# Memory-token sum of squares given its own scratch halves and semaphores, and head-norm squares queued one step earlier

A Trainium2 kernel in raw Bass, reviewed for correctness before it was run.

## The reference

~~~python
import jax, jax.numpy as jnp
from jax import lax
import numpy as np
D_MODEL = 1024
BATCH = 1
SEQ = 512
DEPTH = 2
DEC_BATCH = 1
DEC_SEQ = 64
PAST_LEN = 256
CHUNK = 64
N_A = DEPTH // 2
N_B = DEPTH - N_A
POOL_WINDOWS = (2, 4, 8, 16)
POOL_GROUPS = len(POOL_WINDOWS)
POOL_WIDTH = D_MODEL // 2
POOL_GROUP_DIM = POOL_WIDTH // POOL_GROUPS
POOL_HIST = max(POOL_WINDOWS) - 1
FOX_HEAD_DIM = 64
FOX_WIDTH = D_MODEL // 2
FOX_HEADS = FOX_WIDTH // FOX_HEAD_DIM
MEM_TOKENS = 256
MEM_HEADS = 4
MEM_WIDTH = D_MODEL // 2
MEM_HEAD_DIM = MEM_WIDTH // MEM_HEADS
MIX_WIDTH = POOL_WIDTH + MEM_WIDTH
D_FF = ((8 * D_MODEL // 3 + 255) // 256) * 256
Q_BLOCK = 128
EPS = 1e-6
FORGET_BIAS_INIT = 3.0
FOX_SCALE = FOX_HEAD_DIM ** -0.5
MEM_SCALE = MEM_HEAD_DIM ** -0.5
kernel_name = 'yoco_pool_fox_stream_step'
def rmsnorm(x, g):
    xf = x.astype(jnp.float32)
    y = xf * lax.rsqrt(jnp.mean(xf * xf, axis=-1, keepdims=True) + EPS)
    return (y * g.astype(jnp.float32)).astype(x.dtype)
def pool_mix(u, hist, pos0, w_pool, scale):
    B, L, P = u.shape
    up = jnp.concatenate([hist.astype(u.dtype), u], axis=1).astype(jnp.float32)
    c = jnp.concatenate([jnp.zeros((B, 1, P), jnp.float32), jnp.cumsum(up, axis=1)], axis=1)
    end = c[:, POOL_HIST + 1:]
    pos = pos0 + jnp.arange(L)
    means = []
    for g, w in enumerate(POOL_WINDOWS):
        sl = slice(g * POOL_GROUP_DIM, (g + 1) * POOL_GROUP_DIM)
        start = c[:, POOL_HIST + 1 - w:POOL_HIST + 1 - w + L, sl]
        cnt = jnp.minimum(pos + 1, w).astype(jnp.float32)[None, :, None]
        means.append((end[..., sl] - start) / cnt)
    d = (jnp.concatenate(means, axis=-1) - up[:, POOL_HIST:]).reshape(B, L, POOL_GROUPS, POOL_GROUP_DIM)
    y = jnp.einsum('blgc,gcd->blgd', d, w_pool.astype(jnp.float32)).reshape(B, L, P)
    return (y * scale.astype(jnp.float32)).astype(u.dtype)
def mem_kv(mem, g_mem, w_mem_kv, k_norm_mem):
    B, M, _ = mem.shape
    kv = rmsnorm(mem, g_mem) @ w_mem_kv
    k = rmsnorm(kv[..., :MEM_WIDTH].reshape(B, M, MEM_HEADS, MEM_HEAD_DIM), k_norm_mem)
    v = kv[..., MEM_WIDTH:].reshape(B, M, MEM_HEADS, MEM_HEAD_DIM)
    return k, v
def mem_attend(q, k, v):
    s = jnp.einsum('blhd,bmhd->bhlm', q, k).astype(jnp.float32) * MEM_SCALE
    p = jax.nn.softmax(s, axis=-1).astype(v.dtype)
    return jnp.einsum('bhlm,bmhd->blhd', p, v)
def shared_kv(x, g_kv, w_kv, k_norm_fox, b_f):
    B, L, _ = x.shape
    z = rmsnorm(x, g_kv) @ w_kv
    k = rmsnorm(z[..., :FOX_WIDTH].reshape(B, L, FOX_HEADS, FOX_HEAD_DIM), k_norm_fox)
    v = z[..., FOX_WIDTH:2 * FOX_WIDTH].reshape(B, L, FOX_HEADS, FOX_HEAD_DIM)
    logf = jax.nn.log_sigmoid(z[..., 2 * FOX_WIDTH:].astype(jnp.float32) + b_f.astype(jnp.float32))
    return k, v, logf
def fox_attention(q, k, v, Fq, Fk, q_off):
    B, Lq, H, Dh = q.shape
    kpos = jnp.arange(k.shape[1])
    Fk_t = jnp.swapaxes(Fk, 1, 2)[:, :, None, :]
    def block(args):
        qb, fqb, qpos = args
        s = jnp.einsum('bqhd,bkhd->bhqk', qb, k).astype(jnp.float32) * FOX_SCALE
        s = s + jnp.swapaxes(fqb, 1, 2)[..., None] - Fk_t
        s = jnp.where(kpos[None, :] <= qpos[:, None], s, -jnp.inf)
        p = jax.nn.softmax(s, axis=-1).astype(v.dtype)
        return jnp.einsum('bhqk,bkhd->bqhd', p, v)
    qpos = q_off + jnp.arange(Lq)
    if Lq <= Q_BLOCK:
        return block((q, Fq, qpos))
    nb = Lq // Q_BLOCK
    qs = jnp.swapaxes(q.reshape(B, nb, Q_BLOCK, H, Dh), 0, 1)
    fs = jnp.swapaxes(Fq.reshape(B, nb, Q_BLOCK, H), 0, 1)
    out = lax.map(block, (qs, fs, qpos.reshape(nb, Q_BLOCK)))
    return jnp.swapaxes(out, 0, 1).reshape(B, Lq, H, Dh)
def swiglu(x, g, w_gu, w_down):
    gu = rmsnorm(x, g) @ w_gu
    return (jax.nn.silu(gu[..., :D_FF]) * gu[..., D_FF:]) @ w_down
def trunk(x, pos0, pool_hist, fox_past, mem_k, mem_v, g_mix, w_in, w_out, q_norm_mem,
          w_pool, pool_scale, q_norm_fox, g_kv, w_kv, k_norm_fox, b_f, g_ffn, w_gu, w_down):
    B, L, _ = x.shape
    pool_states = []
    fox_new = None
    for i in range(DEPTH):
        z = rmsnorm(x, g_mix[i]) @ w_in[i]
        qm = rmsnorm(z[..., MIX_WIDTH - MEM_WIDTH:].reshape(B, L, MEM_HEADS, MEM_HEAD_DIM), q_norm_mem[i])
        om = mem_attend(qm, mem_k[i].astype(x.dtype), mem_v[i].astype(x.dtype)).reshape(B, L, MEM_WIDTH)
        if i < N_A:
            u = z[..., :POOL_WIDTH]
            op = pool_mix(u, pool_hist[i], pos0, w_pool[i], pool_scale[i])
            pool_states.append(jnp.concatenate([pool_hist[i].astype(u.dtype), u], axis=1)[:, -POOL_HIST:])
        else:
            if i == N_A:
                k_new, v_new, lf_new = shared_kv(x, g_kv, w_kv, k_norm_fox, b_f)
                fox_new = (k_new, v_new, lf_new)
                if fox_past is None:
                    k_all, v_all, lf_all = k_new, v_new, lf_new
                else:
                    k_all = jnp.concatenate([fox_past[0].astype(k_new.dtype), k_new], axis=1)
                    v_all = jnp.concatenate([fox_past[1].astype(v_new.dtype), v_new], axis=1)
                    lf_all = jnp.concatenate([fox_past[2].astype(jnp.float32), lf_new], axis=1)
                F_all = jnp.cumsum(lf_all, axis=1)
                Fq = F_all[:, -L:]
                q_off = k_all.shape[1] - L
            qf = rmsnorm(z[..., :FOX_WIDTH].reshape(B, L, FOX_HEADS, FOX_HEAD_DIM), q_norm_fox[i - N_A])
            op = fox_attention(qf, k_all, v_all, Fq, F_all, q_off).reshape(B, L, FOX_WIDTH)
        x = x + jnp.concatenate([op, om], axis=-1) @ w_out[i]
        x = x + swiglu(x, g_ffn[i], w_gu[i], w_down[i])
    return x, jnp.stack(pool_states), fox_new
def setup_inputs(seed: int = 0) -> dict:
    key = jax.random.key(seed)
    ks = iter(jax.random.split(key, 40))
    D = D_MODEL
    def nrm(shape, scale=1.0):
        return scale * jax.random.normal(next(ks), shape, jnp.float32)
    def gain(shape):
        return 1.0 + nrm(shape, 0.05)
    inp = {}
    inp['x_prompt'] = nrm((BATCH, SEQ, D))
    inp['x_sample'] = nrm((DEC_BATCH, DEC_SEQ, D))
    inp['state_pool'] = nrm((N_A, DEC_BATCH, POOL_HIST, POOL_WIDTH))
    inp['cache_fox_k'] = nrm((DEC_BATCH, PAST_LEN, FOX_HEADS, FOX_HEAD_DIM))
    inp['cache_fox_v'] = nrm((DEC_BATCH, PAST_LEN, FOX_HEADS, FOX_HEAD_DIM))
    inp['cache_fox_logf'] = jax.nn.log_sigmoid(FORGET_BIAS_INIT + nrm((DEC_BATCH, PAST_LEN, FOX_HEADS)))
    inp['cache_mem_k'] = nrm((DEPTH, DEC_BATCH, MEM_TOKENS, MEM_HEADS, MEM_HEAD_DIM))
    inp['cache_mem_v'] = nrm((DEPTH, DEC_BATCH, MEM_TOKENS, MEM_HEADS, MEM_HEAD_DIM))
    inp['mem_prompt'] = nrm((BATCH, MEM_TOKENS, D))
    inp['g_mix'] = gain((DEPTH, D))
    inp['w_in'] = nrm((DEPTH, D, MIX_WIDTH), D ** -0.5)
    inp['w_out'] = nrm((DEPTH, MIX_WIDTH, D), MIX_WIDTH ** -0.5)
    inp['q_norm_mem'] = gain((DEPTH, MEM_HEAD_DIM))
    inp['g_mem'] = gain((DEPTH, D))
    inp['w_mem_kv'] = nrm((DEPTH, D, 2 * MEM_WIDTH), D ** -0.5)
    inp['k_norm_mem'] = gain((DEPTH, MEM_HEAD_DIM))
    inp['w_pool'] = nrm((N_A, POOL_GROUPS, POOL_GROUP_DIM, POOL_GROUP_DIM), POOL_GROUP_DIM ** -0.5)
    inp['pool_scale'] = 1.0 + nrm((N_A, POOL_WIDTH), 0.1)
    inp['q_norm_fox'] = gain((N_B, FOX_HEAD_DIM))
    inp['g_kv'] = gain((D,))
    inp['w_kv'] = nrm((D, 2 * FOX_WIDTH + FOX_HEADS), D ** -0.5)
    inp['k_norm_fox'] = gain((FOX_HEAD_DIM,))
    inp['b_f'] = FORGET_BIAS_INIT + nrm((FOX_HEADS,), 0.1)
    inp['g_ffn'] = gain((DEPTH, D))
    inp['w_gu'] = nrm((DEPTH, D, 2 * D_FF), D ** -0.5)
    inp['w_down'] = nrm((DEPTH, D_FF, D), D_FF ** -0.5)
    return inp
def reference(x_prompt, x_sample, state_pool, cache_fox_k, cache_fox_v, cache_fox_logf,
              cache_mem_k, cache_mem_v, mem_prompt, g_mix, w_in, w_out, q_norm_mem, g_mem,
              w_mem_kv, k_norm_mem, w_pool, pool_scale, q_norm_fox, g_kv, w_kv, k_norm_fox,
              b_f, g_ffn, w_gu, w_down):
    mks, mvs = [], []
    for i in range(DEPTH):
        mk, mv = mem_kv(mem_prompt, g_mem[i], w_mem_kv[i], k_norm_mem[i])
        mks.append(mk)
        mvs.append(mv)
    mem_k_prompt = jnp.stack(mks)
    mem_v_prompt = jnp.stack(mvs)
    pool_hist0 = jnp.zeros((N_A, x_prompt.shape[0], POOL_HIST, POOL_WIDTH), x_prompt.dtype)
    y_prompt, pool_state_prompt, fox_p = trunk(
        x_prompt, 0, pool_hist0, None, mem_k_prompt, mem_v_prompt, g_mix, w_in, w_out,
        q_norm_mem, w_pool, pool_scale, q_norm_fox, g_kv, w_kv, k_norm_fox, b_f, g_ffn, w_gu, w_down)
    y_sample, pool_state_sample, fox_s = trunk(
        x_sample, PAST_LEN, state_pool, (cache_fox_k, cache_fox_v, cache_fox_logf),
        cache_mem_k, cache_mem_v, g_mix, w_in, w_out, q_norm_mem, w_pool, pool_scale,
        q_norm_fox, g_kv, w_kv, k_norm_fox, b_f, g_ffn, w_gu, w_down)
    fox_k_prompt, fox_v_prompt, fox_logf_prompt = fox_p
    fox_k_sample, fox_v_sample, fox_logf_sample = fox_s
    return (y_prompt, y_sample, pool_state_prompt, fox_k_prompt, fox_v_prompt, fox_logf_prompt,
            mem_k_prompt, mem_v_prompt, pool_state_sample, fox_k_sample, fox_v_sample, fox_logf_sample)
_drawn_inputs = setup_inputs
def setup_inputs(seed=0):
    import zlib
    import numpy as np
    out = dict(_drawn_inputs(seed))
    spreads = {}
    factors = {'cache_fox_logf': 7.337, 'q_norm_mem': 8.0, 'q_norm_fox': 7.929}
    for name, (base, spread) in spreads.items():
        noise = np.random.default_rng([zlib.crc32(name.encode()), seed]).standard_normal(out[name].shape)
        drawn = base * np.exp(spread * noise) if base else spread * noise
        out[name] = __import__('jax').numpy.asarray(drawn.astype(out[name].dtype))
    for name, factor in factors.items():
        out[name] = (out[name] * factor).astype(out[name].dtype)
    return out
~~~

## The kernel before

This version passed the check below.

Parts that the change does not touch are left out, as marked.

~~~python
from contextlib import ExitStack
import numpy as np
import concourse.bass as bass
from concourse import mybir
F32 = mybir.dt.float32
F32R = mybir.dt.float32r
BF16 = mybir.dt.bfloat16
ACT = mybir.ActivationFunctionType
ALU = mybir.AluOpType
AX = mybir.AxisListType
P = 128
EPS = 1e-6
WINDOWS = (2, 4, 8, 16)
NEG = -1.0e38
RAW_SLOTS = 4
SPLIT_SLOTS = 2
def at(base, per=0, i=0):
    if isinstance(i, int) or per == 0:
        return base + (per * i if per else 0)
    return i * per + base
class Step:
    def __init__(self, kind=None, p=None, g=None, view=None, ncol=None, moving=None, evac=None, c=None,
# ... lines 23 to 46 left out
        self.o = o
        self.jobs = jobs
        self.ys = ys
        self.y = y
# ... lines 51 to 67 left out
def encoder_kernel(nc, ins, outs):
    x_prompt, x_sample = ins["x_prompt"], ins["x_sample"]
    D = x_prompt.shape[2]
    L = x_prompt.shape[1]
    LS = x_sample.shape[1]
    T = L + LS
    KC = D // P
    DEPTH = ins["w_in"].shape[0]
    FF = ins["w_down"].shape[1]
    FC = FF // P
    MT_TOK = ins["mem_prompt"].shape[1]
    MK = MT_TOK // P
    HIST = ins["state_pool"].shape[2]
    PAST = ins["cache_fox_k"].shape[1]
    PK = PAST // P
    FH = ins["cache_fox_k"].shape[2]
    FD = ins["cache_fox_k"].shape[3]
    W2 = D // 2
    HC = W2 // P
    HALF = T // 2
    TT = L // P
    NT = TT + 1
    assert L % P == 0 and LS == 64 and DEPTH == 2 and HC == 4 and FD == 64 and FC % 2 == 0
    assert TT == 4 and MK == 2 and PK == 2 and HALF <= 512
    SUB = [(FC + 3 - s) // 4 for s in range(4)]
    SUB0 = [sum(SUB[:s]) for s in range(4)]
    assert sum(SUB) == FC and max(SUB) <= KC
    steps = []
    count = {"panel": 0, "acc": 0, "job": 0, "sq": 0, "x": 0, "xs": 0, "ys": 0, "unit": 0,
             "normed": 0, "load": 0, "store": 0, "zero": 0, "win": 0, "r": 0, "silu": 0, "h": 0, "rm": 0, "sqh": 0, "pool": 0}
    panel_shape = []
    units_before, jobs_before, sq_before, sq_of_norm, rows_by_unit = {}, {}, {}, {}, {}
    branch_acc = {}
    def take(what, n=1):
        count[what] += n
        if what == "job":
            for m in range(count["job"] - n, count["job"]):
                units_before[m] = count["unit"]
        return count[what] - n
    def add(kind, **f):
        s = Step(kind=kind, **f)
        steps.append(s)
        return s
    def panel(view, nk, ncol=P):
        p = take("panel")
        panel_shape.append((nk, ncol))
        return p
    def group(view, ncol, moving, evac, **f):
        p = panel(view, KC, ncol)
        g = take("acc")
        add("group", p=p, g=g, view=view, ncol=ncol, moving=moving, **f)
        add("evac", p=p, g=g, evac=evac, **f)
        return g
    def square(buf, c, g, width):
        h = take("sqh") if g is not None else None
        return add("square", s=take("sq"), buf=buf, c=c, g=g, width=width, m=count["job"], h=h).s
    def norm(s, buf, c, gain, width, block):
        n = add("norm", s=s, m=take("job"), n=take("normed"), buf=buf, c=c, gain=gain,
                width=width, block=block, layer=layer).n
        sq_of_norm[n] = s
        return n
    def turn(name, **f):
        return add("turn", name=name, m=take("job"), **f).m
    def store(name, **f):
        return add("store", name=name, o=take("store"), **f).o
    def resid(layer, which, nsub, pbase):
        f = dict(layer=layer, which=which, nsub=nsub, p=pbase, g=take("acc", KC), o=count["store"],
                 final=layer == DEPTH - 1 and which == "down", body=4 if nsub == 1 else 2)
        if f["final"]:
            f.update(m=take("job", KC))
        else:
            f.update(xs=take("xs", KC), s=take("sq", KC), z=take("zero"), rjob=rjob[0])
        add("resid", **f)
    rjob = [0]
    marks = {}
    def colsof(w, n0, n1):
        return lambda: w[:, :, n0:n1]
    w_in = [ins["w_in"][i].rearrange("(k p) n -> p k n", p=P) for i in range(DEPTH)]
    w_out = [ins["w_out"][i].rearrange("(k p) n -> p k n", p=P) for i in range(DEPTH)]
# ... lines 147 to 150 left out
    def attend(layer, branches):
        units = [(kind, h, t) for kind, heads in branches for h in heads for t in range(NT)]
        u0 = take("unit", len(units))
        rows = []
        for n, (kind, h, t) in enumerate(units):
            per = 1 if kind == "mem" else 2
            c = h // per
            if h % per == 0 and t == 0:
                g = take("acc")
                y = take("ys")
            keys = MT_TOK if kind == "mem" else (P * (t + 1) if t < TT else PAST + LS)
            rows_by_unit[u0 + n] = Step(kind="unit", att=kind, u=u0 + n, h=h, t=t, c=c, e=h % per, per=per,
                                        nq=P if t < TT else LS, nk=keys, g=g, y=y, first=n == 0,
                                        last=(h % per == per - 1 and t == NT - 1), layer=layer)
            rows.append(rows_by_unit[u0 + n])
            branch_acc[layer, c + (HC if kind == "mem" else 0)] = g
        jobs_before[u0], sq_before[u0] = count["job"], count["sq"]
        for n in range(len(rows) + 5):
            if n < len(rows):
# ... lines 170 to 176 left out
            if 0 <= n - 4 < len(rows) and rows[n - 4].last:
                add("branch_hi", r=rows[n - 4])
            if 0 <= n - 5 < len(rows) and rows[n - 5].last:
                add("branch_lo", r=rows[n - 5])
    xsq_of = {}
    for layer in range(DEPTH):
        fill, pend = [], []
        def spread(n):
            for _ in range(min(n, len(fill))):
                fill.pop(0)()
        def normed_head(kind, c, g, width, then=None):
            def squares(turn_):
                s = square(kind, c, g, width)
                norms.append(lambda: norm(s, kind, c, kind, width, kind in ("fq", "fk")))
                if then is not None:
                    thens.append(then)
            return squares
        def step_group(n, make):
            before = [z for z in pend if z[0] <= n and z[2] == "sq"][:1]
            for z in before:
                pend.remove(z)
                z[1](n)
            make()
            for z in [z for z in pend if z[0] <= n and z[2] != "sq"]:
                pend.remove(z)
                z[1](n)
            while norms:
                done = norms.pop(0)()
                if thens:
                    f = thens.pop(0)
                    if f is not None:
                        pend.append((n + 1, f(done), "turn"))
        norms, thens = [], []
        if layer == 0:
            for t in range(NT):
                turn("x", t=t)
            turn("vectors")
            for c in range(KC):
                if c in (0, KC // 2):
                    add("first_panel", p=c // (KC // 2))
                add("split_x0", c=c, xs=take("xs"))
            for c in range(KC):
                square("x0", c, None, T)
            xsq_of[0] = count["sq"]
        add("load_mem", layer=layer, p=count["panel"])
        def mem_split(c):
            return lambda: add("mem_split", layer=layer, c=c, s=take("sq"), jobs=marks["memt", layer])
        now = 0
        order = [c for k in range(HC) for c in ((HC - 1 - k, HC + k) if layer == 0 else (HC + k, k))]
        for n, c in enumerate(order):
            kind = "q" if c >= HC else ("u" if layer == 0 else "fq")
            def make(n=n, c=c, kind=kind):
                g = group(colsof(w_in[layer], c * P, (c + 1) * P), P, "x", kind, c=c % HC,
                          first=n == 0, xs=layer * 2 * KC, layer=layer)
                if n == 0:
                    rjob[0] = take("job")
                    steps.insert(len(steps) - 1, Step(kind="r", m=rjob[0], r=take("r"), s=xsq_of[layer], layer=layer))
                    marks["r"] = steps[-2] if layer == 0 else None
                if n == 1:
                    steps[-2].r = marks["r"]
                if kind == "u":
                    def windows(turn_):
                        pn = take("pool")
                        add("windows", c=c, n=pn, g=count["acc"], o=take("win", c + 4))
                        def product_(turn_):
                            add("pool", c=c, m=take("job"), y=take("ys"), n=pn)
                        pend.append((turn_ + 1, product_, "pool"))
                    pend.append((n + 1, windows, "win"))
                else:
                    pend.append((n + 2, normed_head(kind, c % HC, g, T, None), "sq"))
            step_group(now, make)
            now += 1
            if n == 1 and layer == 0:
                marks["hist"] = turn("hist")
            if n == 1:
                for t in range(MK):
                    turn("mem", t=t, layer=layer)
                marks["memt", layer] = count["job"]
                fill += [mem_split(c_) for c_ in range(KC)]
                fill.append(lambda: add("load_caches", layer=layer, m=marks["memt", layer], mh=(layer + 1) * KC))
                fill.append(lambda: add("rm", m=take("job"), r=take("rm")))
                if layer == 1:
                    fill += [lambda c_=c_: add("split_kv", c=c_, ys=take("ys")) for c_ in range(KC)]
            if n >= 1:
                spread(2 if layer == 0 else 3)
        for c in [c_ for k in range(HC) for c_ in (k, HC + k)]:
            kind = "mk" if c < HC else "mv"
            def make(c=c, kind=kind):
                g = group(colsof(w_mem[layer], c * P, (c + 1) * P), P, "m", kind, c=c % HC,
                          first=c == 0, xs=layer * KC, layer=layer)
                if kind == "mk":
                    pend.append((now + 1, normed_head("mk", c, g, MT_TOK,
                                                      lambda n_: lambda turn_: turn("mk", c=c, n=n_, layer=layer)), "sq"))
                else:
                    pend.append((now + 1, lambda turn_: turn("mv", c=c % HC, g=g, layer=layer), "turn"))
            step_group(now, make)
            now += 1
# ... lines 274 to 325 left out
        for n in range(2 * FC):
            panel(None, KC)
        add("up", layer=layer, p=p, g=take("acc", 2 * FC), j=take("h", FC), xs=layer * 2 * KC + KC,
            m=take("job"), r=take("r"), s=count["sq"])
        rjob[0] = count["job"] - 1
        p = count["panel"]
# ... lines 332 to 334 left out
        resid(layer, "down", 4, p)
        xsq_of[layer + 1] = count["sq"]
    NPANEL = count["panel"]
    GATE_STEPS = 8
    F_STEPS = 7
    DVE_CONSTS = 7 + sum(w - 1 for w in WINDOWS)
    base = 16640
    ctx = ExitStack()
    with ctx:
        def place(name, shape, dt, offset):
            return nc.alloc_sbuf_tensor_at(name, shape, dt, offset=offset)
        XB = KC * T * 4
        o_x = base
# ... lines 348 to 354 left out
        X = place("X", [P, KC, T], F32, o_x)
        XH = place("XH", [P, KC, T], F32R, o_xh)
        XL = place("XL", [P, KC, T], F32R, o_xh + XB)
        HH = place("HH", [P, FC, T], F32R, o_hh)
        HL = place("HL", [P, FC, T], F32R, o_hl)
        RAW = place("RAW", [P, RAW_SLOTS, KC, P], F32, o_raw)
        WH = place("WH", [P, SPLIT_SLOTS, KC, P], F32R, o_wh)
        WL = place("WL", [P, SPLIT_SLOTS, KC, P], F32R, o_wl)
        top = [o_e]
        def small(name, shape, dt):
            size = 2 if dt == BF16 else 4
            for n in shape[1:]:
                size *= n
            size = (size + 31) // 32 * 32
            t = place(name, shape, dt, top[0])
            top[0] += size
            assert top[0] <= 229344, name
            return t
        R = small("R", [P, T], F32)
        RM = small("RM", [P, MT_TOK], F32)
        o_sq = top[0]
        SQ = small("SQ", [P, 2, T], F32)
        o_acc = top[0]
        ACC = small("ACC", [P, T], F32)
        TG = small("TG", [P, T], F32)
        TU = small("TU", [P, T], F32)
        TGU = [TG, TU]
        SQH = place("SQH", [P, T], F32R, o_acc)
        SQL = place("SQL", [P, 2, T], F32R, o_sq)
        IDENT = small("IDENT", [P, P], F32)
        ONES = small("ONES", [P, P], F32)
        ONESR = small("ONESR", [P, P], F32R)
        BLK = small("BLK", [P, P], F32R)
        IDB = small("IDB", [P, P], BF16)
        MASK = small("MASK", [P, P], BF16)
        NVEC = 8 * 7 + 4 + HC + 2
        VROW = small("VROW", [NVEC, P], F32)
        VEC = small("VEC", [P, NVEC], F32)
        GQ = small("GQ", [P, 4], F32)
        BF = small("BF", [FH, 1], F32)
        EPSC = small("EPSC", [P, 2], F32)
        INVC = small("INVC", [P, HC, 16], F32)
        STAT = small("STAT", [P, 3, 4], F32)
        FP = small("FP", [96, L + PAST + LS], BF16)
        NFP = small("NFP", [96, L + PAST + LS], BF16)
        CL = small("CL", [P, PK, FH], F32)
        G_MIX, G_FFN, G_KV, G_MEM = 0, 16, 32, 40
        QN_M, KN_M, PSC, QN_F, KN_F = 56, 58, 60, 64, 65
# ... lines 403 to 405 left out
        MB = KC * MT_TOK * 4
        MH = place("MH", [P, KC, MT_TOK], F32R, a0)
        ML = place("ML", [P, KC, MT_TOK], F32R, b0)
        MTR = place("MTR", [P, KC, MT_TOK], F32, a0 + MB)
        MRAW = place("MRAW", [P, MK, D], F32, b0 + MB)
        UW = HIST + L + HIST + LS
        U = place("U", [P, HC, UW], F32, a0 + 2 * MB)
        FQ = place("FQ", [P, HC, T], F32, a0 + 2 * MB)
        o_l3 = a0 + 2 * MB + HC * UW * 4
        L3 = place("L3", [P, NT + PK, 96], F32, o_l3)
        WP = place("WP", [P, HC, P], F32, o_l3)
        TRI = place("TRI", [P, L], F32, o_l3 + (NT + PK) * 96 * 4)
        assert o_l3 + (NT + PK) * 96 * 4 + L * 4 <= o_hl
        ZQ = place("ZQ", [P, HC, T], F32, b0 + 2 * MB)
        o_cfv = b0 + 2 * MB + HC * T * 4
        CFV = place("CFV", [P, PK, W2], F32, o_cfv)
        HRAW = place("HRAW", [HIST, W2], F32, o_cfv)
        SEL = place("SEL", [96, FH, P], BF16, o_cfv + PK * W2 * 4)
        assert o_cfv + PK * W2 * 4 + FH * P * 2 <= o_raw
        PR = place("PR", [P, 3, 512], F32, a0)
        FT = place("FT", [96, L + PAST + LS], F32, a0)
        PT = place("PT", [P, 2, 512], F32, b0)
        STG = [place("STG0", [P, NT, P], F32, b0 + MB + 4096), place("STG1", [P, NT, P], F32, b0 + 4096)]
        CMK = place("CMK", [P, MK, W2], F32, a0 + MB)
        CFK = place("CFK", [P, PK, W2], F32, a0 + MB + 4096)
        PST = place("PST", [HIST, 2, W2], F32, a0 + MB + 4096)
        CMV = place("CMV", [P, MK, W2], F32, b0 + MB)
        XR = place("XR", [P, TT, D], F32, o_hh)
        XRS = place("XRS", [LS, D], F32, o_hl)
        FK = place("FK", [P, HC, T], F32, c0)
        PW = place("PW", [P, 2, UW], F32, o_hl + XB // 2)
        o_vt = c0 + HC * T * 4
        VT = place("VT", [P, NT, W2], F32, o_vt)
        MKTOK = place("MKTOK", [P, MK, W2], F32, o_vt)
        PD = place("PD", [P, 2, T], F32, o_hh + XB // 2)
        o_c1 = o_vt + NT * W2 * 4
        CFKT = place("CFKT", [P, HC, PAST], F32, o_c1)
        MKT = place("MKT", [P, HC, MT_TOK], F32, o_c1 + 4096)
        MV = place("MV", [P, MK, W2], F32, o_c1 + 8192)
        CMKT = place("CMKT", [P, HC, MT_TOK], F32, o_c1 + 12288)
        YST = [place(f"YST{k}", [P, NT, P], F32, c0 + k * NT * P * 4) for k in range(2)]
        assert o_c1 + 16384 <= o_hh
        LG = small("LG", [P, 6, NT, FH], F32)
        ACCP = ctx.enter_context(nc.psum_tensor("ACCP", [P, 2, 2, 512], F32))
        MISC = ctx.enter_context(nc.psum_tensor("MISC", [P, 2, 2, 512], F32))
        def sem(name):
            return ctx.enter_context(nc.semaphore(name))
        raw_loaded = [sem(f"raw_loaded{i}") for i in range(RAW_SLOTS)]
        hi_ready, lo_ready = sem("hi_ready"), sem("lo_ready")
        panel_used, acc_free = sem("panel_used"), sem("acc_free")
        misc_done, misc_free = sem("misc_done"), sem("misc_free")
        sq_ready, sq_free = sem("sq_ready"), sem("sq_free")
        sqh_ready, sql_ready = sem("sqh_ready"), sem("sql_ready")
        half_taken = sem("half_taken")
        xh_ready, xl_ready = sem("xh_ready"), sem("xl_ready")
        yh_ready, yl_ready = sem("yh_ready"), sem("yl_ready")
        mh_ready, ml_ready = sem("mh_ready"), sem("ml_ready")
        r_ready, rm_ready = sem("r_ready"), sem("rm_ready")
        ln_done = sem("ln_done")
        inv_ready, normed = sem("inv_ready"), sem("normed")
        silu_done, h_ready = sem("silu_done"), sem("h_ready")
        hh_ready, hl_ready = sem("hh_ready"), sem("hl_ready")
        scores_ready, max_ready, probs_ready = sem("scores_ready"), sem("max_ready"), sem("probs_ready")
        recip_ready, probs_normed = sem("recip_ready"), sem("probs_normed")
        probs_turned, pt_ready, pv_done = sem("probs_turned"), sem("pt_ready"), sem("pv_done")
        vec_loaded, mem_loaded, xin_loaded = sem("vec_loaded"), sem("mem_loaded"), [sem(f"xin{t}") for t in range(NT)]
        caches_loaded, hist_loaded, wp_loaded = sem("caches_loaded"), sem("hist_loaded"), sem("wp_loaded")
        fox_loaded, clf_loaded = sem("fox_loaded"), sem("clf_loaded")
        mem_stored, misc_stored = sem("mem_stored"), sem("misc_stored")
        fk_stored = [sem(f"fk_stored{k}") for k in range(2)]
        y_stored = [sem(f"y_stored{k}") for k in range(2)]
        y_last_stored = sem("y_last_stored")
# ... lines 478 to 486 left out
        def halves(w):
            return [(0, w)] if w <= 512 and w != T else [(0, HALF), (HALF, T)]
        def moving_of(kind):
            return {"x": (XH, XL, xl_ready, T), "y": (HH, HL, yl_ready, T),
                    "m": (MH, ML, ml_ready, MT_TOK)}[kind]
        BUF = {"q": ZQ, "fq": FQ, "mk": MKT, "fk": FK}
        def r_scale(act, a, m, r):
# ... lines 494 to 498 left out
        def evac(s, dve, v):
            dve.wait_ge(panel_used, s.p + 1)
            ps = ACCP[:, s.g % 2]
            if s.evac in ("mk", "mv"):
                dve.wait_ge(rm_ready, s.layer + 1)
                dst = MKT[:, s.c] if s.evac == "mk" else TGU[s.c % 2][:, 0:MT_TOK]
                v.tensor_tensor(dst, ps[:, 0, 0:MT_TOK], RM[:], ALU.mult).then_inc(acc_free, 1)
                return
            dve.wait_ge(r_ready, 2 * s.layer + 1)
            if s.evac == "u":
                for dst, b, lo, hi, r0 in ((HIST, 0, 0, HALF, 0), (HIST + HALF, 1, 0, L - HALF, HALF),
                                           (2 * HIST + L, 1, L - HALF, HALF, L)):
                    v.tensor_tensor(U[:, s.c, dst:dst + hi - lo], ps[:, b, lo:hi], R[:, r0:r0 + hi - lo], ALU.mult)\
                        .then_inc(acc_free if r0 == L else half_taken, 1)
                return
            if s.evac == "gate":
                for b, (lo, hi) in enumerate(halves(T)):
                    v.tensor_tensor(TG[0:FH, lo:hi], ps[0:FH, b, 0:hi - lo], R[0:FH, lo:hi], ALU.mult).then_inc(f_evac, 1)
                dve.wait_ge(f_evac, 2)
                dve.wait_ge(clf_loaded, 32)
                v.tensor_scalar(TG[0:FH], TG[0:FH], BF[:, 0:1], None, ALU.add).then_inc(acc_free, 1)
                return
            dst = {"q": ZQ[:, s.c], "fq": FQ[:, s.c], "fk": FK[:, s.c], "fv": TGU[s.c % 2][:]}[s.evac]
# ... lines 522 to 524 left out
        def windows(s, dve, v):
            w = WINDOWS[s.c]
            done = s.o
            dve.wait_ge(acc_free, s.g)
            dve.wait_ge(misc_free, marks["hist"] + 1)
            dve.wait_ge(pads_ready, 1)
            dve.wait_ge(consts_dve, DVE_CONSTS)
# ... lines 532 to 548 left out
            v.tensor_tensor(d[:, 0:w - 1], d[:, 0:w - 1], u[:, q0:q0 + w - 1], ALU.subtract).then_inc(pooled_in, 1)
        def pool(s, dve, v):
            dve.wait_ge(yh_ready, s.y + 1)
            dve.wait_ge(misc_free, s.m + 1)
# ... lines 553 to 559 left out
        VECTORS = [(G_MIX, G_MIX + 16, ins["g_mix"].rearrange("l (k p) -> (l k) p", p=P)),
# ... lines 561 to 566 left out
        def _(sp):
            def load(p, src, per=0, i=0):
                nk, ncol = panel_shape[p]
                src = src if not callable(src) else src()
# ... lines 571 to 608 left out
        def _(gp):
# ... lines 610 to 626 left out
            for s in steps:
                if s.kind == "load_mem":
# ... lines 629 to 633 left out
                    if s.layer == 1:
                        gp.wait_ge(misc_done, marks["hist"] + 1)
                        gp.dma_start(CFV[:], ins["cache_fox_v"][0].rearrange("(t p) h d -> p t (h d)", p=P)).then_inc(fox_loaded, 16)
                        g.memset(SEL[:], 0.0).then_inc(sel_ready, 1)
# ... lines 638 to 691 left out
        def _(act):
# ... lines 693 to 705 left out
            for s in steps:
# ... lines 707 to 710 left out
                elif s.kind == "turn":
# ... lines 712 to 722 left out
                    elif s.name == "mem":
                        src = ps[:, :, :].rearrange("p b (k t) -> p (b k) t", t=P)
                        a.activation(MTR[:, :, s.t * P:(s.t + 1) * P], src, ACT.Copy).then_inc(misc_free, 1)
                    elif s.name == "hist":
                        src = ps[:, 0, 0:HC * 16].rearrange("p (k t) -> p k t", t=16)[:, :, 0:HIST]
                        a.activation(U[:, :, HIST + L:2 * HIST + L], src, ACT.Copy).then_inc(misc_free, 1)
                    elif s.name == "mk":
                        a.activation(MKTOK[:, :, s.c * P:(s.c + 1) * P],
                                     ps[:, 0, 0:MT_TOK].rearrange("p (t c) -> p t c", c=P), ACT.Copy).then_inc(misc_free, 1)
                    elif s.name == "mv":
                        a.activation(MV[:, :, s.c * P:(s.c + 1) * P],
                                     ps[:, 0, 0:MT_TOK].rearrange("p (t c) -> p t c", c=P), ACT.Copy).then_inc(misc_free, 1)
                    elif s.name in ("cmk", "cfk"):
                        dst = CMKT if s.name == "cmk" else CFKT
# ... lines 737 to 754 left out
                elif s.kind == "square":
                    if s.g is not None:
                        act.wait_ge(acc_free, s.g + 1)
                        src = BUF[s.buf][:, s.c]
                    else:
                        act.wait_ge(misc_free, NT + 1)
                        src = X[:, s.c]
                    if s.s >= 2:
                        act.wait_ge(sq_free, s.s - 1)
                    a.activation(SQ[:, s.s % 2, 0:s.width], src, ACT.Square).then_inc(sq_ready, 1)
                elif s.kind == "split_x0":
                    act.wait_ge(misc_free, NT + 1)
                    a.activation(XH[:, s.c], X[:, s.c], ACT.Copy, scale=VEC[:, G_MIX + s.c:G_MIX + s.c + 1]).then_inc(xh_ready, 1)
                elif s.kind == "split_kv":
                    a.activation(HH[:, s.c], X[:, s.c], ACT.Copy, scale=VEC[:, G_KV + s.c:G_KV + s.c + 1]).then_inc(yh_ready, 1)
                elif s.kind == "mem_split":
                    act.wait_ge(misc_free, s.jobs)
                    if s.s >= 2:
                        act.wait_ge(sq_free, s.s - 1)
                    a.activation(SQ[:, s.s % 2, 0:MT_TOK], MTR[:, s.c], ACT.Square).then_inc(sq_ready, 1)
                    v = G_MEM + KC * s.layer + s.c
                    a.activation(MH[:, s.c], MTR[:, s.c], ACT.Copy, scale=VEC[:, v:v + 1]).then_inc(mh_ready, 1)
                elif s.kind in ("r", "rm"):
                    act.wait_ge(misc_done, s.m + 1)
                    if s.kind == "r":
                        r_scale(act, a, s.m, s.r)
                    else:
                        a.activation(RM[:], MISC[:, s.m % 2, 0, 0:MT_TOK], ACT.Ln, bias=EPSC[:, 0:1], scale=1.0 / D).then_inc(misc_free, 1)
                        act.wait_ge(misc_free, s.m + 1)
                        a.activation(RM[:], RM[:], ACT.Exp, scale=-0.5).then_inc(rm_ready, 1)
                elif s.kind == "norm":
                    act.wait_ge(misc_done, s.m + 1)
                    n = FD if s.block else P
                    hv = halves(s.width)
                    for k, (lo, hi) in enumerate(hv):
                        a.activation(SQ[:, s.s % 2, lo:hi], MISC[:, s.m % 2, k, 0:hi - lo], ACT.Ln, bias=EPSC[:, 0:1], scale=1.0 / n)\
                            .then_inc(misc_free if k == len(hv) - 1 else ln_done, 1)
                    act.wait_ge(misc_free, s.m + 1)
                    a.activation(SQ[:, s.s % 2, 0:s.width], SQ[:, s.s % 2, 0:s.width], ACT.Exp, scale=-0.5).then_inc(inv_ready, 1)
                elif s.kind == "pool":
                    act.wait_ge(misc_done, s.m + 1)
                    scale = VEC[:, PSC + s.c:PSC + s.c + 1]
# ... lines 797 to 837 left out
                elif s.kind == "resid":
# ... lines 839 to 855 left out
                    def body(i, last, s=s, gain=gain):
                        nb, ns = s.body, s.nsub
                        for k in range(nb):
# ... lines 859 to 868 left out
                            act.wait_ge(acc_free, at(s.g + k + 1, nb, i))
                            act.wait_ge(sq_free, at(s.s + k - 1, nb, i))
                            a.activation(SQ[:, (s.s + k) % 2], X[:, n], ACT.Square).then_inc(sq_ready, 1)
                            a.activation(XH[:, n], X[:, n], ACT.Copy, scale=VEC[:, bass.ds(n + gain, 1)]).then_inc(xh_ready, 1)
                    turns = KC // s.body
# ... lines 874 to 884 left out
                elif s.kind == "up":
                    def up_body(i, first, last, s=s):
                        for k in range(4):
# ... lines 888 to 896 left out
                            if k % 2 == 0:
                                act.wait_ge(acc_free, at(s.g + k + 1, 4, i))
                                a.activation(TG[:], TG[:], ACT.Silu).then_inc(silu_done, 1)
                            else:
                                act.wait_ge(h_ready, at(s.j + k // 2 + 1, 2, i))
                                a.activation(HH[:, j], TU[:], ACT.Copy).then_inc(hh_ready, 1)
                    up_body(0, True, False)
                    with act.Fori(1, FC // 2 - 1) as i:
# ... lines 905 to 908 left out
        def _(dve):
# ... lines 910 to 922 left out
            def split_lo(q, per=0, i=0):
                if q >= NPANEL:
                    return
                nk, ncol = panel_shape[q]
                dve.wait_ge(hi_ready, at(q + 1, per, i))
                v.tensor_tensor(WL[:, q % SPLIT_SLOTS, 0:nk, 0:ncol], RAW[:, q % RAW_SLOTS, 0:nk, 0:ncol],
                                WH[:, q % SPLIT_SLOTS, 0:nk, 0:ncol], ALU.subtract).then_inc(lo_ready, 1)
            def split_lo_x(dst, x, gain, hi):
                return v.scalar_tensor_tensor(dst, x, gain, hi, ALU.mult, ALU.subtract)
            def sum_squares(q, width, first, acc, per=0, i=0):
                dve.wait_ge(sq_ready, at(q + 1, per, i))
                if first:
                    return v.tensor_copy(acc, SQ[:, q % 2, 0:width]).then_inc(sq_free, 1)
                dve.wait_ge(sq_free, at(q, per, i))
                return v.tensor_tensor(acc, acc, SQ[:, q % 2, 0:width], ALU.add).then_inc(sq_free, 1)
            for s in steps:
                if s.kind == "first_panel":
                    split_lo(s.p)
                elif s.kind == "group":
                    split_lo(s.p + 2)
                elif s.kind == "square" and s.g is None:
                    sum_squares(s.s, T, s.c == 0, ACC[:])
                elif s.kind == "square":
                    dve.wait_ge(sq_ready, s.s + 1)
                    dve.wait_ge(misc_done, s.m)
                    v.tensor_copy(SQH[:, 0:s.width], SQ[:, s.s % 2, 0:s.width]).then_inc(sqh_ready, 1)
                    dve.wait_ge(sqh_ready, s.h + 1)
                    v.tensor_tensor(SQL[:, s.s % 2, 0:s.width], SQ[:, s.s % 2, 0:s.width], SQH[:, 0:s.width],
                                    ALU.subtract).then_inc(sql_ready, 1)
                elif s.kind == "split_x0":
                    dve.wait_ge(xh_ready, s.xs + 1)
                    split_lo_x(XL[:, s.c], X[:, s.c], VEC[:, G_MIX + s.c:G_MIX + s.c + 1], XH[:, s.c]).then_inc(xl_ready, 1)
                elif s.kind == "split_kv":
                    dve.wait_ge(yh_ready, s.ys + 1)
                    split_lo_x(HL[:, s.c], X[:, s.c], VEC[:, G_KV + s.c:G_KV + s.c + 1], HH[:, s.c]).then_inc(yl_ready, 1)
                elif s.kind == "mem_split":
                    sum_squares(s.s, MT_TOK, s.c == 0, TG[:, 0:MT_TOK])
                    dve.wait_ge(mh_ready, KC * s.layer + s.c + 1)
                    vv = G_MEM + KC * s.layer + s.c
                    split_lo_x(ML[:, s.c], MTR[:, s.c], VEC[:, vv:vv + 1], MH[:, s.c]).then_inc(ml_ready, 1)
                elif s.kind == "norm":
                    dve.wait_ge(inv_ready, s.n + 1)
                    gain = {"q": GQ[:, s.layer:s.layer + 1], "fq": GQ[:, 2:3],
                            "mk": VEC[:, KN_M + s.layer:KN_M + s.layer + 1], "fk": VEC[:, KN_F:KN_F + 1]}[s.gain]
                    b = BUF[s.buf][:, s.c]
                    if s.n == 0:
                        dve.wait_ge(gate_act, 2)
                    v.scalar_tensor_tensor(b, b, gain, SQ[:, s.s % 2, 0:s.width], ALU.mult, ALU.mult).then_inc(sq_free, 1)
                elif s.kind == "evac":
                    evac(s, dve, v)
                elif s.kind == "windows":
                    windows(s, dve, v)
                elif s.kind == "pool":
                    pool(s, dve, v)
                elif s.kind == "log_sigmoid":
                    dve.wait_ge(misc_free, s.m)
# ... lines 979 to 1063 left out
                elif s.kind == "up":
                    def up_body(i, first, last, s=s):
                        for k in range(4):
# ... lines 1067 to 1078 left out
                            if k % 2:
                                dve.wait_ge(acc_free, at(s.g + k + 1, 4, i))
                                dve.wait_ge(silu_done, at(s.j + k // 2 + 1, 2, i))
                                v.tensor_tensor(TU[:], TG[:], TU[:], ALU.mult).then_inc(h_ready, 1)
                                dve.wait_ge(hh_ready, at(s.j + k // 2 + 1, 2, i))
                                v.tensor_tensor(HL[:, j], TU[:], HH[:, j], ALU.subtract).then_inc(hl_ready, 1)
                    up_body(0, True, False)
                    with dve.Fori(1, FC // 2 - 1) as i:
# ... lines 1087 to 1089 left out
        def _(pe):
# ... lines 1091 to 1121 left out
            def sum_of_squares(s):
                misc_ready(s.m)
                pe.wait_ge(sq_free, s.s)
                sums(s.m, ONES, ACC, T, None)
            pe.wait_ge(consts, 6)
            pe.wait_ge(consts_dve, DVE_CONSTS)
            for s in steps:
# ... lines 1129 to 1134 left out
                elif s.kind == "turn":
# ... lines 1136 to 1151 left out
                    elif s.name == "mk":
                        pe.wait_ge(sq_free, sq_of_norm[s.n] + 1)
                        turn_blocks(s.m, [(ps[:, 0, k * P:(k + 1) * P], MKT[:, s.c, k * P:(k + 1) * P], P) for k in range(MK)])
                    elif s.name == "mv":
# ... lines 1156 to 1171 left out
                    elif s.name in ("fk", "fv"):
                        if s.name == "fk":
                            pe.wait_ge(sq_free, sq_of_norm[s.n] + 1)
                            src = FK[:, s.c]
                        else:
# ... lines 1177 to 1213 left out
                elif s.kind == "scores":
                    r = s.r
                    if r.first:
                        pe.wait_ge(misc_free, jobs_before[r.u])
                        pe.wait_ge(sq_free, sq_before[r.u])
                        if r.layer == 1:
                            pe.wait_ge(f_steps, F_STEPS)
# ... lines 1221 to 1223 left out
                    S = MISC[0:r.nq, 0, r.u % 2]
# ... lines 1225 to 1302 left out
                elif s.kind == "up":
                    def up_body(i, first, s=s):
                        for k in range(4):
# ... lines 1306 to 1308 left out
                            if first and k == 0:
                                misc_ready(s.m)
                                pe.wait_ge(sq_free, s.s)
                                sums(s.m, ONES, ACC, T, None)
                    up_body(0, True)
                    with pe.Fori(1, FC // 2) as i:
                        up_body(i, False)
_INS = ["x_prompt", "x_sample", "state_pool", "cache_fox_k", "cache_fox_v", "cache_fox_logf", "cache_mem_k",
        "cache_mem_v", "mem_prompt", "g_mix", "w_in", "w_out", "q_norm_mem", "g_mem", "w_mem_kv", "k_norm_mem",
        "w_pool", "pool_scale", "q_norm_fox", "g_kv", "w_kv", "k_norm_fox", "b_f", "g_ffn", "w_gu", "w_down"]
def kernel(**inputs):
    import concourse.bacc as bacc
    from concourse.bass_utils import run_bass_kernel_spmd
    B, L, D = inputs["x_prompt"].shape
    DB, LS, _ = inputs["x_sample"].shape
    NA, _, HIST, PW = inputs["state_pool"].shape
    _, _, FH, FD = inputs["cache_fox_k"].shape
    DEPTH, _, M, MHEADS, MD = inputs["cache_mem_k"].shape
# ... lines 1327 to 1335 left out
    for name in _INS:
        a = np.ascontiguousarray(inputs[name])
        arrays[f"in_{name}"] = a
        ins[name] = nc.dram_tensor(f"in_{name}", a.shape, mybir.dt.from_np(a.dtype), kind="ExternalInput").ap()
    outs = {name: nc.dram_tensor(f"out_{name}", shape, F32, kind="ExternalOutput").ap() for name, shape in shapes.items()}
# ... lines 1341 to 1344 left out
~~~

## The change

The squares of the memory tokens leave the shared SQ ring and go to two 256-column halves of TU, with their own pair `msq_ready` / `msq_free`. The SQ ring is then used only by the squares of x and of the normalised heads. With the rings separate, each head's square can be queued at the end of the previous group step, ahead of the filler work, while its norm still follows the next group. ScalarE and VectorE therefore have the square and its high/low split ready before TensorE needs them.

~~~diff
--- before.py
+++ after.py
@@ -93,9 +93,9 @@
     SUB0 = [sum(SUB[:s]) for s in range(4)]
     assert sum(SUB) == FC and max(SUB) <= KC
     steps = []
     count = {"panel": 0, "acc": 0, "job": 0, "sq": 0, "x": 0, "xs": 0, "ys": 0, "unit": 0,
-             "normed": 0, "load": 0, "store": 0, "zero": 0, "win": 0, "r": 0, "silu": 0, "h": 0, "rm": 0, "sqh": 0, "pool": 0}
+             "normed": 0, "load": 0, "store": 0, "zero": 0, "win": 0, "r": 0, "silu": 0, "h": 0, "rm": 0, "msq": 0, "sqh": 0, "pool": 0}
     panel_shape = []
     units_before, jobs_before, sq_before, sq_of_norm, rows_by_unit = {}, {}, {}, {}, {}
     branch_acc = {}
     def take(what, n=1):
@@ -191,12 +191,8 @@
                 if then is not None:
                     thens.append(then)
             return squares
         def step_group(n, make):
-            before = [z for z in pend if z[0] <= n and z[2] == "sq"][:1]
-            for z in before:
-                pend.remove(z)
-                z[1](n)
             make()
             for z in [z for z in pend if z[0] <= n and z[2] != "sq"]:
                 pend.remove(z)
                 z[1](n)
@@ -205,8 +201,11 @@
                 if thens:
                     f = thens.pop(0)
                     if f is not None:
                         pend.append((n + 1, f(done), "turn"))
+            for z in [z for z in pend if z[0] <= n + 1 and z[2] == "sq"][:1]:
+                pend.remove(z)
+                z[1](n + 1)
         norms, thens = [], []
         if layer == 0:
             for t in range(NT):
                 turn("x", t=t)
@@ -219,9 +218,9 @@
                 square("x0", c, None, T)
             xsq_of[0] = count["sq"]
         add("load_mem", layer=layer, p=count["panel"])
         def mem_split(c):
-            return lambda: add("mem_split", layer=layer, c=c, s=take("sq"), jobs=marks["memt", layer])
+            return lambda: add("mem_split", layer=layer, c=c, s=take("msq"), jobs=marks["memt", layer])
         now = 0
         order = [c for k in range(HC) for c in ((HC - 1 - k, HC + k) if layer == 0 else (HC + k, k))]
         for n, c in enumerate(order):
             kind = "q" if c >= HC else ("u" if layer == 0 else "fq")
@@ -378,8 +377,9 @@
         ACC = small("ACC", [P, T], F32)
         TG = small("TG", [P, T], F32)
         TU = small("TU", [P, T], F32)
         TGU = [TG, TU]
+        MSQ = [slice(0, MT_TOK), slice(MT_TOK, 2 * MT_TOK)]
         SQH = place("SQH", [P, T], F32R, o_acc)
         SQL = place("SQL", [P, 2, T], F32R, o_sq)
         IDENT = small("IDENT", [P, P], F32)
         ONES = small("ONES", [P, P], F32)
@@ -455,8 +455,9 @@
         panel_used, acc_free = sem("panel_used"), sem("acc_free")
         misc_done, misc_free = sem("misc_done"), sem("misc_free")
         sq_ready, sq_free = sem("sq_ready"), sem("sq_free")
         sqh_ready, sql_ready = sem("sqh_ready"), sem("sql_ready")
+        msq_ready, msq_free = sem("msq_ready"), sem("msq_free")
         half_taken = sem("half_taken")
         xh_ready, xl_ready = sem("xh_ready"), sem("xl_ready")
         yh_ready, yl_ready = sem("yh_ready"), sem("yl_ready")
         mh_ready, ml_ready = sem("mh_ready"), sem("ml_ready")
@@ -769,10 +770,10 @@
                     a.activation(HH[:, s.c], X[:, s.c], ACT.Copy, scale=VEC[:, G_KV + s.c:G_KV + s.c + 1]).then_inc(yh_ready, 1)
                 elif s.kind == "mem_split":
                     act.wait_ge(misc_free, s.jobs)
                     if s.s >= 2:
-                        act.wait_ge(sq_free, s.s - 1)
-                    a.activation(SQ[:, s.s % 2, 0:MT_TOK], MTR[:, s.c], ACT.Square).then_inc(sq_ready, 1)
+                        act.wait_ge(msq_free, s.s - 1)
+                    a.activation(TU[:, MSQ[s.s % 2]], MTR[:, s.c], ACT.Square).then_inc(msq_ready, 1)
                     v = G_MEM + KC * s.layer + s.c
                     a.activation(MH[:, s.c], MTR[:, s.c], ACT.Copy, scale=VEC[:, v:v + 1]).then_inc(mh_ready, 1)
                 elif s.kind in ("r", "rm"):
                     act.wait_ge(misc_done, s.m + 1)
@@ -955,9 +956,14 @@
                 elif s.kind == "split_kv":
                     dve.wait_ge(yh_ready, s.ys + 1)
                     split_lo_x(HL[:, s.c], X[:, s.c], VEC[:, G_KV + s.c:G_KV + s.c + 1], HH[:, s.c]).then_inc(yl_ready, 1)
                 elif s.kind == "mem_split":
-                    sum_squares(s.s, MT_TOK, s.c == 0, TG[:, 0:MT_TOK])
+                    dve.wait_ge(msq_ready, s.s + 1)
+                    if s.c == 0:
+                        v.tensor_copy(TG[:, 0:MT_TOK], TU[:, MSQ[s.s % 2]]).then_inc(msq_free, 1)
+                    else:
+                        dve.wait_ge(msq_free, s.s)
+                        v.tensor_tensor(TG[:, 0:MT_TOK], TG[:, 0:MT_TOK], TU[:, MSQ[s.s % 2]], ALU.add).then_inc(msq_free, 1)
                     dve.wait_ge(mh_ready, KC * s.layer + s.c + 1)
                     vv = G_MEM + KC * s.layer + s.c
                     split_lo_x(ML[:, s.c], MTR[:, s.c], VEC[:, vv:vv + 1], MH[:, s.c]).then_inc(ml_ready, 1)
                 elif s.kind == "norm":
~~~

## The check

The check is the build for the chip, then a run in the instruction-level simulator with its race detector on. The run must end, and the outputs must be finite and agree with the reference within bounds. The ways it can end:

A. it passes
B. a data race: two accesses to the same memory (SBUF, PSUM or DRAM) that nothing orders, a PSUM bank conflict among them
C. a semaphore race: a wait that different increments can meet, or an increment or clear that is not ordered with a wait and can change what the wait sees
D. deadlock or hang: instructions wait on each other for ever, whether the build finds the cycle, the simulator stops, or the run times out
E. NaN or inf turns up in an output or on the way
F. wrong values: finite, but they differ from the reference by more than the check allows
G. a read of memory that was never written or still holds another tile's data, or an access out of bounds
H. the build refuses the kernel: no space, an operand or instruction that the hardware rules do not allow, or a check of the builder such as low-precision accumulation
I. the chip stops the program with an error

## The review, before the run

**TU as the new scratch.** ACT writes `TU[:, MSQ[s.s % 2]]` and DVE reads it. The halves are columns 0:256 and 256:512 of a 576-column tile, so they are disjoint and in bounds.
- RAW: DVE waits `msq_ready >= s.s + 1`.
- WAR: ACT waits `msq_free >= s.s - 1`, which is the read by split s-2 of the same half. In layer 1, s=8 waits for 7 and s=9 for 8, so the counts carry over. Each split increments each semaphore once, 16 in all.

**Other users of TU.**
- The `mv` evacuation writes `TGU[1]` on DVE, after every mem_split in step order. ACT's writes are already ordered by the `msq_ready` waits DVE passed.
- Layer 0 has 10 fill items against 7×2 slots, and layer 1 has 18 against 7×3. No split slips into the mem loop.
- Layer 0's `up` reads TU last in DVE's `HL[:, j] = TU - HH`. ACT's first layer-1 write follows the down resid, where ACT waits `acc_free` from DVE instructions after that read. This is ordered.
- In layer 0 nothing visible touches TU before s=0, so skipping the wait for s<2 is sound.

**TG accumulation.** For c>0, DVE waits `msq_free >= s.s`, so the previous add has landed. The `rm` step carries only m and r and no sq index, and ACT never uses its r. Its PE wait is hidden, but most likely counts `ml_ready`, which still follows the TG add in DVE order.

**Numbering of sq.** Layer 0 now has x0 as 0..7 and heads as 8..15, with resid from 16. `xsq_of`, `sq_before`, `sq_of_norm` and the `up` count all read the live counter, so nothing depends on the eight removed numbers. `sq_free` must rise in index order. A square is now followed by fillers before its norm. That would break if mem_split still took sq numbers, but it takes `msq`.

**Square slots.** The old start-of-step-n slot is the new end-of-step-(n-1) slot, since the test is `z[0] <= n + 1`. Worked for both layers, the picks match:
- Layer 0 uses slots 3, 5, 7, 9 for q and 10, 11, 13, 15 for mk.
- In layer 1, eight heads fill slots 2..9, then mk takes 10, 11, 13, 15.

Each norm is emitted in the following step, before the next square is queued, so `norms` and `thens` stay paired.

**SQH over ACC, SQL over SQ.** DVE waits `misc_done >= s.m` with m taken earlier. The jobs no longer covered are the layer-1 mem turns and `rm`, and neither reads ACC or SQH. The r job and the previous norm job are still below m. SQ slot reuse is guarded by `sq_free >= s.s - 1`.

**Deadlock.** `windows` for the first u waits for the hist turn, a later step. In layer 0 the first q head (n=1) is due at 3, so its square comes at the end of step 2, after the hist turn. Layer 1's first square, at the end of step 1, needs only DVE's evac 0 and the r job.

**Least trusted place.** The drain of `pend` after the groups is hidden. If it is `while pend` and the last group were a normed head due one step later, its square would be queued, `pend` would be empty, and the norm would never be emitted. PE would then wait on `sq_free` for ever. In the visible mem loop the last group is mv, whose turn keeps `pend` non-empty. The hidden fk/fv loop most likely uses the same key-then-value order, but the code shown does not prove it.

**Rest.** Arithmetic, dtypes and shapes are unchanged. PSUM use is unchanged, still guarded by `misc_done` and `misc_free`. The two extra semaphores stay below the 256 on the core, of which some are reserved.

Chances: A 0.81, B 0.06, C 0.02, D 0.07, E 0.01, F 0.02, G 0.005, H 0.005, I 0.00.

Forecast: A

## The result

The version passed the check.

## Which parts matter

Each of these was run through the same check:

- the change without its part at lines 773 to 959 (from `act.wait_ge(sq_free, s.s - 1)`) of the kernel before: failed with a data race ("RaceCondition: Single-core race (core 0) / READ(SQ_59) without proper synchronization with prior op WRITE(SQ_59) which is Activation instruction #39, but this READ is only synchronized with Activation instructions through #36. / Prior Instruction I-661 : ACT Activation wait:S[misc_free]>=10 out=[dt.float32@SQ_59_set:[[1152, 128], [1, 256]]] in=[dt.float32@MTR_83_set:[[2048, 128], [1, 256]], 0, 1, 0] func=ActivationFunctionType.Square  update:S[sq_ready]++1")

## Why

The change touches four things that could break it: the numbering of the `sq` ring, the scratch in `TU`, the sum in `TG`, and the place of the head squares in the step order.

**Numbering.** `mem_split` now draws `s=take("msq")`, and both engines use `msq_ready` and `msq_free`. The run with a part left out shows that these belong together. It kept the new counter but put back `sq_ready`, `sq_free` and `SQ` on both engines. The eight `x0` squares already hold `sq` numbers 0 to 7. `sum_squares` for split 0 then waits `sq_ready` >= 1, which the `x0` squares have met long before. The read is free to run ahead of the memory square. The detector reported such a read of `SQ`, with the write reading `MTR_83_set`; it does not say which split. With separate semaphores, count s + 1 can only come from split s.

**Why the rings had to separate.** In layer 0 the first q head's square is now queued at the end of step 2, and `spread(2)` adds two splits before its norm in step 3. Under the old numbering, splits 0 and 1 hold 8 and 9, the square 10 and split 2 number 11. VectorE would wait `dve.wait_ge(sq_free, at(q, per, i))` for 11. Only 10 increments have come, and the eleventh is the head's norm, which stands later in VectorE's own program. Moving the squares alone would therefore hang by this count (not run).

**`TU`.** The halves are columns 0:256 and 256:512 of 576.
- A half is rewritten only after `act.wait_ge(msq_free, s.s - 1)`, which covers the read by split s - 2.
- Layer 1 goes on from s = 8, and its first wait is for 7, so the counts carry over.
- The `mv` evacuations and the `up` stage also write `TU`. Ten fillers against fourteen slots in layer 0, and eighteen against twenty-one in layer 1, stand before the first `mv` group in step order. `msq_free` does not order layer 1's first splits after layer 0's `up`; the review puts that on the `acc_free` waits of the down resid.

**`TG`.** For c > 0, VectorE waits `dve.wait_ge(msq_free, s.s)`, so the preceding add has landed. The `mv` evacuations into `TG` wait on `rm_ready`, which follows the `rm` job that takes the sum.

**Square and norm order.** The new test `z[0] <= n + 1` at the end of step n picks what the old test picked at the start of step n + 1. The norm still follows the next group. For the layer-1 squares at the ends of steps 1 and 4, `dve.wait_ge(misc_done, s.m)` now covers fewer jobs (the mem turns and `rm` are taken after them), but the r job, whose sum reads `ACC` beneath `SQH`, and the previous norm's job are still below m.

**Not settled.** No run isolates the move of the squares or the use of `TU` against another scratch. The lines that empty `pend` after the last group, and TensorE's wait before the `rm` sum, are left out above; the pass shows only that they hold as a whole.

## On a chip

The pass says nothing about whether queuing the squares earlier saves time; nothing shown measures it. The Trainium skill's VectorE page reports that a same-engine read-after-write without a semaphore can read stale data on trn2, and the code supplies that wait for the `TG` sum with `dve.wait_ge(msq_free, s.s)`. No chip run is shown.

## The review in hindsight

The forecast was right. The step that decided it was the remark that a square is now followed by fillers before its norm and "That would break if mem_split still took sq numbers, but it takes `msq`", together with the count of both semaphores across the two layers. The part left out confirms that the new counter fails with the old semaphores and buffer.

The slot-by-slot matching of the old and new square positions also holds when recounted, as does the argument that layer 0's first head square comes after the hist turn. The place trusted least, the emptying of `pend`, was fairly marked as unproved by the code shown, and the pass closed it. The review named the break under the old numbering but did not work it out; with 8 `x0` squares and two splits ahead, the wait for 11 against 10 increments would have made it concrete.

## What to carry to other kernels

When one user of a shared ring is given its own counter, check that its semaphores and its buffer move with it on every engine; a fresh number tested against an old semaphore can be met by earlier increments and then orders nothing, as the run with a part left out showed. When work is queued earlier, list what now stands between it and the step that frees its slot, and look for a wait in that stretch on the same free count. Then check that waits whose threshold is taken at queuing time still cover the accesses they guard.
